# A change to a kernel

A Trainium2 kernel in raw Bass. Each change is traced through the code before it is run; then its result is given, and at the end why.

## The inputs

From the reference program:

~~~python
D_MODEL = 2048
BATCH = 1
SEQ = 256
DEPTH = 1
GRID_W = 64
CTX_LEN = 256
RET_HEADS = 4
RET_DK = 256
RET_DV = 256
GLA_HEADS = 4
GLA_DK = 128
GLA_DV = 256
GLA_LOW_RANK = 16
GLA_GATE_NORM = 16.0
CHUNK = 64
D_FF = ((8 * D_MODEL // 3 + 255) // 256) * 256
ROPE_BASE = 10000.0
EPS = 1e-6
RET_QK = RET_HEADS * RET_DK
RET_VW = RET_HEADS * RET_DV
GLA_KW = GLA_HEADS * GLA_DK
GLA_VW = GLA_HEADS * GLA_DV
SPLIT_SIZES = (RET_QK, RET_VW, GLA_KW, GLA_VW, 2 * GLA_LOW_RANK,
               RET_QK, RET_VW, GLA_KW, GLA_VW, D_MODEL, D_MODEL)
N_CTX_COLS = RET_QK + RET_VW + GLA_KW + GLA_VW + 2 * GLA_LOW_RANK
D_IN = sum(SPLIT_SIZES)
kernel_name = 'hybrid_retention_gla_block'
_drawn_inputs = setup_inputs
def setup_inputs(seed: int = 0) -> dict:
    key = jax.random.key(seed)
    ks = jax.random.split(key, 24)
    f32 = jnp.float32
    def nrm(k, shape, scale):
        return jax.random.normal(k, shape, f32) * scale
    ret_init = np.log(-np.log(1.0 - np.exp(np.linspace(np.log(1.0 / 32), np.log(1.0 / 512), RET_HEADS))))
    ret_decay = jnp.asarray(ret_init, f32)[None, None, :] + nrm(ks[10], (DEPTH, 2, RET_HEADS), 0.05)
    return {
        'x': nrm(ks[0], (BATCH, SEQ, D_MODEL), 1.0),
        'c': nrm(ks[1], (BATCH, D_MODEL), 1.0),
        'ctx': nrm(ks[2], (BATCH, CTX_LEN, D_MODEL), 1.0),
        'c_ctx': nrm(ks[3], (D_MODEL,), 1.0),
        'w_mod': nrm(ks[4], (DEPTH, D_MODEL, 6 * D_MODEL), 0.5 * D_MODEL ** -0.5),
        'b_mod': nrm(ks[5], (DEPTH, 6 * D_MODEL), 0.01),
        'norm_mix_pre': 1.0 + nrm(ks[6], (DEPTH, D_MODEL), 0.05),
        'norm_mix_post': 1.0 + nrm(ks[7], (DEPTH, D_MODEL), 0.05),
        'norm_ffn_pre': 1.0 + nrm(ks[8], (DEPTH, D_MODEL), 0.05),
        'norm_ffn_post': 1.0 + nrm(ks[9], (DEPTH, D_MODEL), 0.05),
        'w_in': nrm(ks[11], (DEPTH, D_MODEL, D_IN), D_MODEL ** -0.5),
        'ret_decay': ret_decay,
        'gla_a_up': nrm(ks[12], (DEPTH, 2, GLA_LOW_RANK, GLA_KW), GLA_LOW_RANK ** -0.5),
        'gla_a_bias': nrm(ks[13], (DEPTH, 2, GLA_KW), 0.01),
        'ret_gn': 1.0 + nrm(ks[14], (DEPTH, RET_VW), 0.05),
        'gla_gn': 1.0 + nrm(ks[15], (DEPTH, GLA_VW), 0.05),
        'w_up_ret': nrm(ks[16], (DEPTH, RET_VW, D_MODEL), RET_VW ** -0.5),
        'w_up_gla': nrm(ks[17], (DEPTH, GLA_VW, D_MODEL), GLA_VW ** -0.5),
        'w_out': nrm(ks[18], (DEPTH, D_MODEL, D_MODEL), D_MODEL ** -0.5),
        'ffn_w_gate': nrm(ks[19], (DEPTH, D_MODEL, D_FF), D_MODEL ** -0.5),
        'ffn_w_up': nrm(ks[20], (DEPTH, D_MODEL, D_FF), D_MODEL ** -0.5),
        'ffn_w_down': nrm(ks[21], (DEPTH, D_FF, D_MODEL), D_FF ** -0.5),
    }
def setup_inputs(seed=0):
    import zlib
    import numpy as np
    out = dict(_drawn_inputs(seed))
    spreads = {}
    factors = {'b_mod': 3.098,
     'norm_mix_post': 3.506,
     'norm_ffn_pre': 2.85,
     'norm_ffn_post': 3.806,
     'gla_a_bias': 8.0,
     'ret_gn': 5.467,
     'gla_gn': 5.275}
    for name, (base, spread) in spreads.items():
        noise = np.random.default_rng([zlib.crc32(name.encode()), seed]).standard_normal(out[name].shape)
        drawn = base * np.exp(spread * noise) if base else spread * noise
        out[name] = __import__('jax').numpy.asarray(drawn.astype(out[name].dtype))
    for name, factor in factors.items():
        out[name] = (out[name] * factor).astype(out[name].dtype)
    return out
~~~

## The kernel

This version passes the check below. Parts that the changes do not touch are left out, as marked.

~~~python
import math
from contextlib import ExitStack
import numpy as np
import concourse.bass as bass
from concourse import mybir
F32 = mybir.dt.float32
F32R = mybir.dt.float32r
U8 = mybir.dt.uint8
ALU = mybir.AluOpType
ACT = mybir.ActivationFunctionType
AX_X = mybir.AxisListType.X
P = 128
D = 2048
KT = D // P
L = 256
MT = L // P
N = 512
RH, RDK = 4, 256
# ... lines 19 to 31 left out
MOD_BLOCKS = 8
QUARTERS = 4
# ... lines 34 to 43 left out
    before = (s < np.arange(L + 1)[None, :]).astype(f).reshape(MT, P, L + 1).transpose(1, 0, 2)
    after = (s > np.arange(L)[None, :]).astype(f).reshape(MT, P, L).transpose(1, 0, 2)
# ... lines 46 to 56 left out
def build(nc, x, c, ctx_in, c_ctx, w_mod, b_mod, norm_mix_pre, norm_mix_post, norm_ffn_pre, norm_ffn_post,
# ... lines 58 to 65 left out
    with ExitStack() as ctx:
# ... lines 67 to 75 left out
        def S(name):
            if name not in sems:
                sems[name] = ctx.enter_context(nc.semaphore(name))
            return sems[name]
# ... lines 80 to 83 left out
        h_hi = keep("h_hi", [P, KT, L], F32R)
        h_lo = keep("h_lo", [P, KT, L], F32R)
        stage_off = cursor[0]
        stage = keep("stage", [P, 4, N])
        ident = keep("ident", [P, P])
        ones = keep("ones", [P, 1])
        rope = keep("rope", [P, 2, MT, P])
        before = keep("before", [P, MT, L + 1])
        after = keep("after", [P, MT, L])
# ... lines 93 to 100 left out
        mod_t = keep("mod_t", [P, 32, 2])
        scale1 = keep("scale1", [P, 2, KT])
# ... lines 103 to 107 left out
        rstd = keep("rstd", [P, 4])
# ... lines 109 to 115 left out
        def reg(name, shape, kb, dt=F32):
            return at(name, shape, dt, base + kb * K)
        xn = at("xn", [P, 4, D], F32, h_off)
        xr_t = reg("xr_t", [P, KT, 4 * P], 0)
        acc = reg("acc", [P, 4, D], 0)
        hc_hi = reg("hc_hi", [P, KT, L], 32, F32R)
        hc_lo = reg("hc_lo", [P, KT, L], 48, F32R)
# ... lines 123 to 163 left out
        up_t = reg("up_t", [P, 2, MT, N], 40)
        mg = reg("mg", [P, MT, N], 48)
        y = reg("y", [P, MT, D], 54)
# ... lines 167 to 173 stand in the diff
        hid_n = reg("hid_n", [P, MT, N], 88)
        sg = at("sg", [P, MT, N], F32, stage_off)
        g2w = at("g2w", [P, D], F32, stage_off)
        y2 = at("y2", [P, MT, D], F32, h_off)
        hs2 = at("hs2", [P, MT, D], F32, h_off + 16 * K)
# ... lines 179 to 182 left out
        def bank(b, n=1):
            return psf[:, b * N:(b + n) * N]
# ... lines 185 to 187 left out
        stored = [S(f"stage_stored{b}") for b in range(4)]
# ... lines 189 to 202 left out
        opening += [("ctx", QUARTERS - 1, e) for e in range(2)]
        mod_end = [opening.index(("mod", n, 7)) for n in range(MOD_BLOCKS)]
# ... lines 205 to 213 left out
        def _(sp):
# ... lines 215 to 222 left out
            sp.dma_start(ident[:, :], k_ident).then_inc(S("rows_landed"), 16)
# ... lines 224 to 228 left out
            for at_, (kind, n, j) in enumerate(opening):
# ... lines 230 to 233 left out
                if kind == "mod":
                    slot(at_, 0, w_mod_k, 2 * j, (n % 2) * D + (n // 2) * N)
# ... lines 236 to 267 left out
            for m in range(MT):
                for n in range(OUT_BLOCKS):
                    sp.wait_ge(S("final_ready"), OUT_BLOCKS * m + n + 1)
# ... lines 271 to 276 stand in the diff
                pool.dma_start(rows2[r0:r0 + n, :], v.rearrange("(r q) -> r q", q=P)).then_inc(S("rows2_landed"), 16)
            pool.dma_start(take[:, :], k_take).then_inc(S("rows2_landed"), 16)
# ... lines 279 to 287 left out
            pool.tensor_tensor(rstd[:, :], ssq[:, :], minus_half[:, :], ALU.pow).then_inc(S("rstd_ready"), 1)
# ... lines 289 to 292 left out
            pool.wait_ge(S("gate_rows_set"), 2)
            for d in range(2):
# ... lines 295 to 300 stand in the diff
            pool.dma_start(gkc[:, :, :], pc_t[:, :, C_GK:C_GK + GH * GDK]).then_inc(S("gkc_landed"), 16)
            for d in range(2):
# ... lines 303 to 307 left out
            pool.tensor_scalar(lg[:, :], lg[:, :], -1.0, None, ALU.mult).then_inc(S("lg_ready"), 1)
# ... lines 309 to 311 left out
            for h in range(RH):
                if h > 0:
                    pool.wait_ge(S("dist_sum"), h)
                pool.tensor_scalar(d_tmp[:, :, :], dist[:, 1, :, :], lg[:, RH + h:RH + h + 1], None, ALU.mult)\
                    .then_inc(S("dist_part"), 1)
                pool.tensor_scalar(dmat[:, h, 2:4, :], dist[:, 0, :, :], lg[:, h:h + 1], None, ALU.mult)\
                    .then_inc(S("dist_part"), 1)
                pool.wait_ge(S("dist_part"), 2 * h + 2)
                pool.tensor_tensor(dmat[:, h, 2:4, :], dmat[:, h, 2:4, :], d_tmp[:, :, :], ALU.add)\
# ... lines 321 to 323 left out
            def add_ctx_decay(h):
                pool.wait_ge(S("dctx_exp"), h + 1)
                pool.tensor_tensor(dmat[:, h, 0:2, :], dmat[:, h, 0:2, :], d_ctx[:, h, :, :], ALU.add)\
# ... lines 327 to 349 left out
            def head(i, last):
                pool.wait_ge(S("r_qk_landed"), i * 32 + 32)
                for n, t in enumerate((r_q, r_k)):
                    a, b = t[:, :, 0:P], t[:, :, P:2 * P]
                    for e, (u, f) in enumerate(((a, 0), (b, 1), (a, 1), (b, 0))):
                        pool.tensor_tensor(r_tmp[:, e, :, :], u, rope[:, f, :, :], ALU.mult)\
                            .then_inc(S("rope_prod"), 1)
                    pool.wait_ge(S("rope_prod"), i * 8 + (4 * n + 4))
                    pool.tensor_tensor(a, r_tmp[:, 0, :, :], r_tmp[:, 1, :, :], ALU.subtract).then_inc(S("rope_ready"), 1)
                    pool.tensor_tensor(b, r_tmp[:, 2, :, :], r_tmp[:, 3, :, :], ALU.add).then_inc(S("rope_ready"), 1)
# ... lines 360 to 377 left out
                if not last:
                    pool.wait_ge(S("r_o_done"), i + 1)
                    pool.wait_ge(S("g_o_done"), i + 1)
                    load_v(i + 1)
# ... lines 382 to 387 stand in the diff
            for b, blocks in ((0, 10), (1, 10), (2, 9), (3, 9)):
                pool.wait_ge(stored[b], 16 * blocks)
# ... lines 390 to 395 left out
            pool.wait_ge(stored[2], 16 * 10)
            pool.wait_ge(stored[3], 16 * 10)
# ... lines 398 to 405 stand in the diff
            pool.wait_ge(S("gla_head_done"), RH + 1)
            pool.wait_ge(S("ret_head_done"), RH + 1)
            pool.wait_ge(stored[2], 16 * 12)
            pool.wait_ge(stored[3], 16 * 12)
            pool.wait_ge(stored[0], 16 * 14)
            pool.wait_ge(stored[1], 16 * 14)
            pool.dma_start(gate_s[:, 0, :, :], px_t[:, :, C_GATE_A:C_GATE_A + N]).then_inc(S("gate_landed0"), 16)
            pool.dma_start(gate_s[:, 1, :, :], px_t[:, :, C_GATE_A + D:C_GATE_A + D + N]).then_inc(S("gate_landed1"), 16)
            pool.wait_ge(stored[2], 16 * 14)
            pool.wait_ge(stored[3], 16 * 14)
            pool.wait_ge(stored[0], 16 * 15)
            pool.wait_ge(stored[1], 16 * 15)
            with pool.Fori(0, OUT_BLOCKS - 1) as i:
                for g in range(2):
                    pool.wait_ge(S(f"gate_used{g}"), i + 1)
                    pool.dma_start(gate_s[:, g, :, :], px_t[:, :, bass.ds(i * N + (C_GATE_A + g * D + N), N)])\
                        .then_inc(S(f"gate_landed{g}"), 16)
            pool.wait_ge(w_used, S_OUT)
            pool.dma_start(hs[:, :, :], x.rearrange("(m p) n -> p m n", p=P)).then_inc(S("res_landed"), 16)
            pool.dma_start(g1w[:, :], gwd[0:1, :].broadcast_to([P, D])).then_inc(S("res_landed"), 16)
            pool.wait_ge(S("ssy_ready"), 2)
            pool.tensor_tensor(rstd[:, 0:MT], ssq[:, 0:MT], minus_half[:, 0:MT], ALU.pow).then_inc(S("rstd_ready"), 1)
            for m in range(MT):
                pool.wait_ge(S("hs_ready"), m + 1)
                pool.dma_start(hsd[m * P:(m + 1) * P, :], hs[:, m, :]).then_inc(S("hs_stored"), 16)
            pool.wait_ge(S("ssh_ready"), 1)
            pool.tensor_tensor(rstd[:, 2:4], ssq[:, 2:4], minus_half[:, 0:MT], ALU.pow).then_inc(S("rstd_ready"), 1)
# ... lines 433 to 436 left out
            pool.dma_start(g2w[:, :], gwd[1:2, :].broadcast_to([P, D])).then_inc(S("end_landed"), 16)
            pool.wait_ge(S("ssy_ready"), 4)
            pool.tensor_tensor(rstd[:, 0:MT], ssq[:, 0:MT], minus_half[:, 0:MT], ALU.pow).then_inc(S("rstd_ready"), 1)
# ... lines 440 to 448 stand in the diff
                if isinstance(s, int):
                    s, j = 0, s + j
# ... lines 451 to 455 left out
                act.activation(w_hi[:, j % SPLIT, :, :], raw[:, j % RAW, :, :], ACT.Copy).then_inc(w_high, 1)
            def stage_ctx(b, group):
                act.wait_ge(w_used, b * 8 + (S_CTX + 8))
                for m in range(4):
                    if not isinstance(b, int) or b > 0:
                        act.wait_ge(stored[m], b * 16)
                    act.activation(stage[:, m, :], bank(4 * group + m), ACT.Copy).then_inc(staged[m], 1)
            def store_ctx(b):
                for m in range(4):
                    act.wait_ge(staged[m], b + 1)
                    act.dma_start((px if m < 2 else pc)[m % 2 * P:(m % 2 + 1) * P, bass.ds(b * N, N)], stage[:, m, :])\
                        .then_inc(stored[m], 16)
            def store_lat(i, t):
                for m in range(2):
                    b = 2 * (t % 2) + m
                    act.wait_ge(staged[b], i + (CTX_BLOCKS + t // 2 + 1))
                    act.dma_start(px[m * P:(m + 1) * P, bass.ds(i * (2 * N) + (C_RQ + t * N), N)], stage[:, b, :])\
                        .then_inc(stored[b], 16)
            def stage_lat(i, t):
                act.wait_ge(w_used, i * 16 + (S_LAT + 8 * (t + 1)))
                for m in range(2):
                    b = 2 * (t % 2) + m
                    act.wait_ge(stored[b], i * 16 + 16 * (CTX_BLOCKS + t // 2))
                    act.activation(stage[:, b, :], bank(b), ACT.Copy).then_inc(staged[b], 1)
            def load_chunk(i, n, g, k):
                if not isinstance(i, int) or n >= 2:
                    act.wait_ge(S("wm_used"), i * 16 + (n - 1))
                act.dma_start(wm[:, n % 2, :], w_mod_k[:, k, bass.ds(i * D + (2 + g) * D, D)])\
# ... lines 484 to 487 left out
            act.activation(c4[:, 0:2, :], csil[:, :].rearrange("p (s k) -> p s k", s=2), ACT.Copy).then_inc(S("cols_ready"), 1)
            act.activation(cols[:, :], bank(7)[:, 0:112], ACT.Copy).then_inc(S("cols_ready"), 1)
            act.wait_ge(S("cols_turned"), 2)
            act.activation(cols2[:, :], bank(6)[:, 0:96], ACT.Copy).then_inc(S("cols_ready"), 1)
            def take_mod_row(n):
                act.wait_ge(w_used, mod_end[n] + 1)
                act.activation(mod_row[:, n, :], bank(4 + n % 2)[0:4, :], ACT.Copy).then_inc(S("mod_row_ready"), 1)
            def high_pair(k):
                act.wait_ge(S("h1_ready"), k // 2 + 1)
                act.activation(h_hi[:, k:k + 2, :], xr_t[:, k:k + 2, 0:L], ACT.Copy)
                act.activation(hc_hi[:, k:k + 2, :], xr_t[:, k:k + 2, L:2 * L], ACT.Copy).then_inc(S("h1_hi"), 1)
            for s in range(len(opening)):
# ... lines 500 to 508 left out
                if s in (8, 9):
                    act.wait_ge(S("rstd_ready"), 1)
                    for m in (2 * (s - 8),):
                        act.activation(xn[:, m, :], xn[:, m, :], ACT.Copy, scale=rstd[:, m:m + 1]).then_inc(S("x_scaled"), 1)
                if s in XR_AT:
                    k = 2 * XR_AT.index(s) + 1
                    act.wait_ge(S("x_turned"), k + 1)
# ... lines 516 to 524 stand in the diff
            high_pair(KT - 2)
            act.wait_ge(S("mod_cols_done"), MOD_BLOCKS)
            load_chunk(0, 0, 0, 0)
# ... lines 528 to 552 left out
            act.activation(ga_hi[:, :, :], ga_w[:, :, :], ACT.Copy).then_inc(S("ga_hi_ready"), 1)
            def at_pre(p):
                if p == 3:
# ... lines 556 to 563 stand in the diff
                        act.activation(t, bank(4, 4), ACT.Abs).then_inc(S("la_step"), 1)
                    else:
                        act.wait_ge(S("la_step"), 3 * d + step)
                        if step == 1:
# ... lines 568 to 580 stand in the diff
                if p == 30:
                    act.wait_ge(S("gw_turned"), 1)
                    act.activation(gw_rows[:, :], bank(5)[0:2 * KT, 0:P], ACT.Copy).then_inc(S("gw_rows_ready"), 1)
                if p in (34, 38, 42, 46):
# ... lines 585 to 589 left out
                    act.activation(dmat[:, h, 0:2, :], dist[:, 2, :, :], ACT.Exp, scale=lg[:, h:h + 1])
                    act.activation(d_ctx[:, h, :, :], dist[:, 3, :, :], ACT.Exp, scale=lg[:, RH + h:RH + h + 1])\
# ... lines 592 to 607 left out
            with act.Fori(0, RH) as i:
                for p in range(16):
# ... lines 610 to 613 left out
                    if p == 1:
                        act.wait_ge(S("g_qk_turned"), i + 1)
                        act.activation(g_qkt[:, 0, :], bank(6)[:, 0:L], ACT.Copy, scale=GDK ** -0.5)\
                            .then_inc(S("g_qkt_ready"), 1)
                        act.activation(g_qkt[:, 1, :], bank(6)[:, L:2 * L], ACT.Copy).then_inc(S("g_qkt_ready"), 1)
# ... lines 619 to 635 left out
                    if p == 7:
                        act.wait_ge(S("r_qk_turned"), i + 1)
                        act.activation(r_qt[:, :, :], bank(5).rearrange("p (f n) -> p f n", f=2), ACT.Copy,
                                       scale=RDK ** -0.5).then_inc(S("r_qkt_ready"), 1)
# ... lines 640 to 650 left out
            for g in range(2):
                act.wait_ge(S("ret_head_done" if g == 0 else "gla_head_done"), RH + 1)
                act.activation(o_hi[:, g, :, :], o_t[:, g, :, :], ACT.Copy).then_inc(S("o_hi_ready"), 1)
            def turn_merged(n):
                act.wait_ge(S("turned"), n + 1)
                act.activation(h_hi[:, bass.ds(n * 4, 4), :], bank(4, 2).rearrange("p (q n) -> p q n", q=4), ACT.Copy)\
# ... lines 657 to 689 left out
                split(S_FFN, j)
            square_y(OUT_BLOCKS - 1, junk, S_FFN, 0)
            for m in range(MT):
# ... lines 693 to 701 stand in the diff
                    .then_inc(S("turned_hi"), 1)
            def ffn_block(s, n, prev):
                for j in range(16):
                    if prev is None and j < 8:
# ... lines 706 to 708 left out
                        for e in range(2):
                            k = 2 * j + e
                            act.activation(h2f[:, j % 2, e, :], bank(4 + j % 4)[:, e * L:(e + 1) * L], ACT.Identity,
                                           scale=mod2[:, 1, k:k + 1], bias=mod2[:, 0, k:k + 1]).then_inc(S("h2f_ready"), 1)
                        act.wait_ge(S("h2f_ready"), 2 * j + 2)
                        act.activation(h_hi[:, 2 * j:2 * j + 2, :], h2f[:, j % 2, :, :], ACT.Copy).then_inc(S("h2_hi_ready"), 1)
# ... lines 715 to 737 left out
        def _(dve):
            def split(s, j):
# ... lines 740 to 742 left out
                dve.tensor_tensor(w_lo[:, j % SPLIT, :, :], raw[:, j % RAW, :, :],
                                  w_hi[:, j % SPLIT, :, :].bitcast(F32), ALU.subtract).then_inc(w_low, 1)
            def add_chunk(i, n, g, k):
# ... lines 746 to 748 left out
                if k == 0:
                    dve.tensor_scalar(a, wm[:, b, :], csil[:, k:k + 1], None, ALU.mult).then_inc(S("wm_used"), 1)
                else:
                    dve.wait_ge(S("wm_used"), i * 16 + n)
                    dve.scalar_tensor_tensor(out=a, in0=wm[:, b, :], scalar=csil[:, k:k + 1], in1=a,
                                             op0=ALU.mult, op1=ALU.add).then_inc(S("wm_used"), 1)
# ... lines 755 to 757 left out
            dve.tensor_tensor(c4[:, 2:4, :], csil[:, :].rearrange("p (s k) -> p s k", s=2), c4[:, 0:2, :].bitcast(F32),
                              ALU.subtract).then_inc(S("c4_ready"), 1)
            def modulate(q):
                dve.wait_ge(S("cols_ready"), 3)
                dve.wait_ge(S("mod_cols_done"), 2 * q + 2)
                for a in range(2):
                    k = slice(a * KT + 4 * q, a * KT + 4 * q + 4)
                    dve.tensor_tensor(mod_t[:, k, :], bank(6)[:, 0:64].rearrange("p (k s) -> p k s", s=2)[:, k, :],
                                      cols[:, 80:112].rearrange("p (k o) -> p k o", o=1)[:, k, :].broadcast_to([P, 4, 2]),
                                      ALU.add).then_inc(S("mod_ready"), 1)
                dve.wait_ge(S("mod_ready"), 2 * q + 2)
                for e in range(2):
                    dve.scalar_tensor_tensor(out=scale1[:, e, 4 * q:4 * q + 4], in0=mod_t[:, KT + 4 * q:KT + 4 * q + 4, e],
# ... lines 771 to 788 stand in the diff
                    dve.tensor_scalar(ssq[:, :], ssq[:, :], 1.0 / D, EPS, ALU.mult, ALU.add).then_inc(S("ssq_ready"), 1)
                if s == 14:
                    dve.wait_ge(S("consts_landed"), 16 * 5)
                    dve.tensor_copy(mask[:, :, :], mask_f[:, :, :]).then_inc(S("mask_ready"), 1)
                if s in (9, 10):
                    dve.wait_ge(S("rstd_ready"), 1)
                    for m in (2 * (s - 9) + 1,):
                        dve.tensor_scalar(xn[:, m, :], xn[:, m, :], rstd[:, m:m + 1], None, ALU.mult)\
                            .then_inc(S("x_scaled_odd"), 1)
                if s in XR_AT:
# ... lines 799 to 822 stand in the diff
                split(S_CTX + 8, j)
            with dve.Fori(0, 2) as i:
# ... lines 825 to 831 left out
                split(S_CTX + 48, j)
            dve.wait_ge(S("ga_hi_ready"), 1)
# ... lines 834 to 847 stand in the diff
                if p == 28:
                    dve.wait_ge(S("mod2_done"), 4)
                    m = bank(4)[:, 0:64]
                    dve.tensor_tensor(mod2[:, :, :], m[:, KT:3 * KT].rearrange("p (a k) -> p a k", a=2),
                                      cols2[:, KT:3 * KT].rearrange("p (a k) -> p a k", a=2), ALU.add)\
                        .then_inc(S("mod2_step"), 1)
                    for d, (a, b) in enumerate(((0, 64), (48, 80))):
                        dve.tensor_tensor(gw_cols[:, d, :], m[:, a:a + KT], cols2[:, a:a + KT], ALU.add)\
                            .then_inc(S("mod2_step"), 1)
                    dve.wait_ge(S("mod2_step"), 3)
                    dve.scalar_tensor_tensor(out=mod2[:, 1, :], in0=mod2[:, 1, :], scalar=1.0, in1=cols[:, 3 * KT:4 * KT],
                                             op0=ALU.add, op1=ALU.mult).then_inc(S("mod2_step"), 1)
                    dve.tensor_tensor(gw_cols[:, :, :], gw_cols[:, :, :],
                                      cols2[:, 64:96].rearrange("p (a k) -> p a k", a=2), ALU.mult)\
# ... lines 862 to 869 left out
            def exponents(i, first):
                for e in range(4):
# ... lines 872 to 879 left out
                    dve.tensor_tensor(q[:, :, 1, :], view(0, 1)[:, :, 1, :], mid(0), ALU.subtract)
                    dve.tensor_tensor(q[:, :, 0, :], mid(1), view(1, 0)[:, :, 0, :], ALU.subtract)
                    dve.tensor_tensor(k[:, :, 0, :], mid(0), view(0, 1)[:, :, 0, :], ALU.subtract)
                    last = dve.tensor_tensor(k[:, :, 1, :], view(1, 0)[:, :, 1, :], mid(1), ALU.subtract)
# ... lines 884 to 907 left out
            with dve.Fori(0, RH) as i:
                for p in range(16):
                    if p == 0:
                        exponents(i, 0)
                        dve.tensor_tensor(g_st[:, 1:2, :], cum[:, 1, bass.ds(i, 1), L:L + 1].broadcast_to([P, 1, L]),
                                          cum[:, 1, bass.ds(i, 1), 0:L], ALU.subtract).then_inc(S("g_st_arg"), 1)
                    if p == 3:
# ... lines 915 to 920 left out
                        dve.tensor_tensor(g_a[:, 0:2, :], bank(7)[:, 0:L].rearrange("p (a n) -> p a n", a=2),
                                          ident[:, :].rearrange("p (o n) -> p o n", o=1).broadcast_to([P, 2, P]),
                                          ALU.mult).then_inc(S("g_diag_ready"), 1)
# ... lines 924 to 960 left out
                    if p == 12:
                        dve.wait_ge(S("r_silu"), i + 1)
                        for m in range(MT):
                            dve.scalar_tensor_tensor(out=r_g[:, m, :], in0=bank(4)[:, m * RDK:(m + 1) * RDK],
                                                     scalar=mv[:, 0, m, 0:1], in1=r_g[:, m, :],
                                                     op0=ALU.subtract, op1=ALU.mult).then_inc(S("r_centred"), 1)
# ... lines 967 to 979 left out
                    if p == 14:
                        dve.wait_ge(S("r_on_turned"), i + 1)
                        dve.tensor_tensor(o_t[:, 0, bass.ds(i * 2, 2), :], bank(5).rearrange("p (a n) -> p a n", a=2),
                                          cols[:, bass.ds(i * 2 + 64, 2)].rearrange("p (a o) -> p a o", o=1)
                                          .broadcast_to([P, 2, L]), ALU.mult).then_inc(S("ret_head_done"), 1)
                    if p == 15:
                        dve.wait_ge(S("g_on_turned"), i + 1)
                        dve.tensor_tensor(o_t[:, 1, bass.ds(i * 2, 2), :], bank(7).rearrange("p (a n) -> p a n", a=2),
                                          cols[:, bass.ds(i * 2 + 72, 2)].rearrange("p (a o) -> p a o", o=1)
                                          .broadcast_to([P, 2, L]), ALU.mult).then_inc(S("gla_head_done"), 1)
# ... lines 990 to 994 left out
            def merge(j, n):
                if j in (0, 4):
# ... lines 997 to 999 left out
                    dve.tensor_tensor(up_t[:, g, :, :], bank(2 - 2 * g, 2).rearrange("p (m n) -> p m n", m=MT),
                                      gate_s[:, g, :, :], ALU.mult).then_inc(S(f"gate_used{g}"), 1)
                if j == 4:
                    dve.wait_ge(S("gate_used0"), n + 1)
                    dve.wait_ge(S("gate_used1"), n + 1)
                    dve.tensor_tensor(mg[:, :, :], up_t[:, 0, :, :], up_t[:, 1, :, :], ALU.add).then_inc(S("mg_ready"), 1)
                if j == 6:
                    hh = bass.ds(n * 4, 4)
                    dve.wait_ge(S("turned_hi"), n + 1)
                    dve.tensor_tensor(h_lo[:, hh, :], bank(4, 2).rearrange("p (q n) -> p q n", q=4),
                                      h_hi[:, hh, :].bitcast(F32), ALU.subtract).then_inc(S("turned_lo"), 1)
# ... lines 1011 to 1016 left out
            def scale_y(n, yy, w, first):
# ... lines 1018 to 1023 left out
                dve.tensor_tensor(yy[:, :, n * N:(n + 1) * N], bank(2 * pair, 2).rearrange("p (m n) -> p m n", m=MT),
                                  w[:, n * N:(n + 1) * N].rearrange("p (o n) -> p o n", o=1).broadcast_to([P, MT, N]),
                                  ALU.mult).then_inc(S("y_scaled"), 1)
# ... lines 1027 to 1036 left out
            def mean_squares(r):
                dve.tensor_reduce(ssq[:, 0:MT], ssy[:, :, :], AX_X, ALU.add).then_inc(S("ssy_ready"), 1)
                dve.wait_ge(S("ssy_ready"), 2 * r - 1)
                dve.tensor_scalar(ssq[:, 0:MT], ssq[:, 0:MT], 1.0 / D, EPS, ALU.mult, ALU.add).then_inc(S("ssy_ready"), 1)
            mean_squares(1)
            dve.wait_ge(S("rstd_ready"), 2)
            dve.wait_ge(S("y_scaled"), OUT_BLOCKS)
            for m in range(MT):
                dve.scalar_tensor_tensor(out=hs[:, m, :], in0=y[:, m, :], scalar=rstd[:, m:m + 1], in1=hs[:, m, :],
# ... lines 1046 to 1051 stand in the diff
                    dve.wait_ge(S("silu_ready"), n + 1)
                    dve.tensor_tensor(hid_n[:, :, :], bank(0, 2).rearrange("p (m n) -> p m n", m=MT), sg[:, :, :], ALU.mult)\
                        .then_inc(S("hid_n_ready"), 1)
                if j == 6:
                    hh = bass.ds(n * 4, 4)
                    dve.wait_ge(S("turned_hi"), n + (OUT_BLOCKS + 1))
                    dve.tensor_tensor(hid_lo[:, hh, :], bank(4, 2).rearrange("p (q n) -> p q n", q=4),
                                      hid_hi[:, hh, :].bitcast(F32), ALU.subtract).then_inc(S("turned_lo"), 1)
            for j in range(16):
                if j < 8:
                    dve.wait_ge(S("h2_hi_ready"), j + 1)
                    dve.tensor_tensor(h_lo[:, 2 * j:2 * j + 2, :], h2f[:, j % 2, :, :],
                                      h_hi[:, 2 * j:2 * j + 2, :].bitcast(F32), ALU.subtract).then_inc(S("h2_lo_ready"), 1)
# ... lines 1065 to 1079 left out
            dve.wait_ge(S("rstd_ready"), 4)
            dve.wait_ge(S("y_scaled"), 2 * OUT_BLOCKS)
            for m in range(MT):
                for n in range(OUT_BLOCKS):
                    t = y2[:, m, n * N:(n + 1) * N]
                    dve.scalar_tensor_tensor(out=t, in0=t, scalar=rstd[:, m:m + 1], in1=hs2[:, m, n * N:(n + 1) * N],
                                             op0=ALU.mult, op1=ALU.add).then_inc(S("final_ready"), 1)
        @block.tensor
        def _(pe):
# ... lines 1089 to 1105 left out
            pe.transpose(bank(7)[:, 0:112], rows[0:112, :], ident[0:112, 0:112]).then_inc(S("cols_turned"), 1)
            pe.wait_ge(S("rows2_landed"), 16 * 4)
            pe.transpose(bank(6)[:, 0:96], rows2[:, :], ident[0:96, 0:96]).then_inc(S("cols_turned"), 1)
# ... lines 1109 to 1120 left out
            for s, (kind, n, j) in enumerate(opening):
# ... lines 1122 to 1131 left out
                else:
                    pe.wait_ge(S("h1_lo"), 2 * n + j + 1)
                    if n == 0 and j == 0:
                        pe.wait_ge(S("xr_ready_odd"), KT // 2)
                        pe.wait_ge(S("xr_ready"), KT // 2)
                    products(s, 0, 4 * n + 2 * j, KT - 1, CTX, 0)
                if s + 5 in XR_AT:
# ... lines 1139 to 1142 left out
                    for k in (2 * XR_AT.index(s + 5), 2 * XR_AT.index(s + 5) + 1):
                        if k >= 4:
                            pe.wait_ge(S("xr_ready_odd" if k % 2 else "xr_ready"), (k - 4) // 2 + 1)
                        for m in range(4):
                            last = pe.transpose(bank(k % 4)[:, m * P:(m + 1) * P], xn[:, m, k * P:(k + 1) * P], ident[:, :])
                        last.then_inc(S("x_turned"), 1)
                if s - 2 in mod_end and s < mod_end[-1]:
                    take_mod_columns(mod_end.index(s - 2))
                if s == mod_end[-1]:
# ... lines 1152 to 1157 left out
            pe.wait_ge(S("mod_ready"), 2 * QUARTERS)
# ... lines 1159 to 1165 left out
            for n, (hi, lo) in enumerate(((h_hi, h_lo), (hc_hi, hc_lo))):
                o = bank(4)[0:2 * LOW, n * L:(n + 1) * L]
                for k in range(KT):
                    pe.matmul(o, ga_hi[:, k, :], hi[:, k, :], start=k == 0, stop=False)
                    pe.matmul(o, ga_hi[:, k, :], lo[:, k, :], start=False, stop=False)
# ... lines 1171 to 1178 stand in the diff
                        pe.wait_ge(S("la_ready"), 1)
# ... lines 1180 to 1187 stand in the diff
                    for h in range(GH):
                        for m in range(MT):
# ... lines 1190 to 1197 stand in the diff
                            t = (after if d == 0 else before)[:, m, q * P:(q + 1) * P]
                            last = pe.matmul(bank(4 + 2 * d + q), t, la[:, d, 2 + m, :], start=m == 0, stop=m == MT - 1)
                    last.then_inc(S("ctx_sums_done"), 1)
# ... lines 1201 to 1208 left out
                if p == 29:
                    pe.wait_ge(S("mod2_step"), 5)
                    pe.transpose(bank(5)[0:2 * KT, 0:P], gw_cols[:, :, :].rearrange("p a k -> p (a k)"), ident[:, :])\
# ... lines 1212 to 1224 left out
            def at_head(i, p):
                if p == 0:
                    pe.wait_ge(S("g_qk_landed"), i * 32 + 32)
                    for a, t in enumerate((g_q, g_k)):
                        for m in range(MT):
                            last = pe.transpose(bank(6)[:, a * L + m * P:a * L + (m + 1) * P], t[:, m, :], ident[:, :])
# ... lines 1231 to 1336 left out
            def turn_columns(src, ready, freed, n):
# ... lines 1338 to 1340 left out
                for q in range(4):
                    for m in range(MT):
                        last = pe.transpose(bank(4, 2)[:, q * L + m * P:q * L + (m + 1) * P],
                                            src[:, m, q * P:(q + 1) * P], ident[:, :])
# ... lines 1345 to 1360 left out
            for n in range(OUT_BLOCKS):
# ... lines 1362 to 1365 left out
                for j in range(8):
                    if n == 0 and j in (0, 6):
                        pe.wait_ge(S("turned_lo"), 3 if j == 0 else 4)
                    products(S_OUT + 8 * n, j, 2 * j, KT - 1, LAT, 2 * (1 - n % 2))
                    if n == 0 and j == 2:
# ... lines 1371 to 1383 stand in the diff
                    if prev is not None:
                        pe.wait_ge(S("silu_ready" if g == 0 else "hid_n_ready"), n)
# ... lines 1386 to 1428 left out
~~~

## The check

Each version is built for the chip and then run in the instruction-level simulator with its race detector on. The run must end, and the outputs must be finite and agree with the reference within bounds. A version can fail by a data race, a semaphore race, a deadlock, NaN or inf, wrong values, a read of memory that it has not written, or a refusal by the build. The simulator fills memory that was never written with NaN and refuses most reads of bytes that still belong to an earlier tile.

## Change 1, to the kernel above

~~~diff
--- before.py
+++ after.py
@@ -167,7 +167,7 @@
         hs = reg("hs", [P, MT, D], 0)
         g1w = reg("g1w", [P, D], 16)
         junk = reg("junk", [P, D], 24)
-        h2n = reg("h2n", [P, MT, D], 32)
+        diag = reg("diag", [P, MT, P], 32)
         h2f = reg("h2f", [P, 2, 2, L], 48)
         hid_hi = reg("hid_hi", [P, FF_BLOCKS * 4, L], 0, F32R)
         hid_lo = reg("hid_lo", [P, FF_BLOCKS * 4, L], 44, F32R)
@@ -271,6 +271,18 @@
                     sp.dma_start(out[m * P:(m + 1) * P, n * N:(n + 1) * N], y2[:, m, n * N:(n + 1) * N])\
                       .then_inc(S("out_stored"), 16)
             sp.wait_ge(S("out_stored"), 16 * MT * OUT_BLOCKS)
+        def scale_pair(eng, k0):
+            for k in (k0, k0 + 1):
+                for e in range(2):
+                    t = xr_t[:, k, e * L:(e + 1) * L]
+                    last = eng.tensor_scalar(t, t, scale1[:, e, k:k + 1], mod_t[:, k, e:e + 1], ALU.mult, ALU.add)
+            last.then_inc(S("h1_ready"), 1)
+        def low_pair(eng, k):
+            eng.wait_ge(S("h1_hi"), k // 2 + 1)
+            for e, (lo, hi) in enumerate(((h_lo, h_hi), (hc_lo, hc_hi))):
+                last = eng.tensor_tensor(lo[:, k:k + 2, :], xr_t[:, k:k + 2, e * L:(e + 1) * L],
+                                         hi[:, k:k + 2, :].bitcast(F32), ALU.subtract)
+            last.then_inc(S("h1_lo"), 1)
         @block.gpsimd
         def _(pool):
             for r0, n, v in ((0, 64, b_mod[2 * D:6 * D]), (64, 16, norm_mix_post), (80, 16, norm_ffn_post)):
@@ -295,6 +307,13 @@
                 pool.dma_start(a_up[d * LOW:(d + 1) * LOW, d, :], gla_a_up[d]).then_inc(S("a_up_landed"), 16)
             pool.dma_start(a_up[2 * LOW:2 * LOW + 1, :, :], gla_a_bias.rearrange("(a d) n -> a d n", a=1))\
                 .then_inc(S("a_up_landed"), 16)
+            pool.wait_ge(S("xr_ready"), KT // 2)
+            pool.wait_ge(S("xr_ready_odd"), KT // 2)
+            for q in range(QUARTERS - 1):
+                pool.wait_ge(S("scale1_ready"), 2 * q + 2)
+                for k in (4 * q, 4 * q + 2):
+                    scale_pair(pool, k)
+                    low_pair(pool, k)
             for m in range(4):
                 pool.wait_ge(stored[m], 16 * 5)
             pool.wait_ge(S("ga_done"), 1)
@@ -382,6 +401,8 @@
                     pool.wait_ge(S("r_on_turned"), i + 1)
                     load_r_gate(i + 1)
                     pool.wait_ge(S("g_on_turned"), i + 1)
+                    pool.wait_ge(stored[0], 16 * 11)
+                    pool.wait_ge(stored[1], 16 * 11)
                     load_g_gate(i + 1)
             for h in range(RH - 1):
                 add_ctx_decay(h)
@@ -398,8 +419,6 @@
             load_g_gate(0)
             add_ctx_decay(RH - 1)
             pool.wait_ge(S("gw_stored"), 16)
-            pool.wait_ge(stored[0], 16 * 11)
-            pool.wait_ge(stored[1], 16 * 11)
             with pool.Fori(0, RH - 1) as i:
                 head(i, False)
             head(RH - 1, True)
@@ -440,9 +459,10 @@
         def chunk_of(n):
             return n // KT, n % KT
         def late_chunk(p):
-            return 48 + 2 * (p // 3) + p % 3 if p % 3 < 2 and p < 24 else None
+            return 48 + CHUNK_AT.index(p) if p in CHUNK_AT else None
+        CHUNK_AT = [0, 1, 2, 3, 4, 5, 6, 9, 10, 11, 12, 15, 16, 17, 18, 21]
         XR_AT = list(range(15, 23))
-        H1_AT = [mod_end[n] + 7 for n in (1, 3, 5)]
+        H1_AT = [mod_end[n] + 5 for n in (1, 3, 5)]
         @block.scalar
         def _(act):
             def split(s, j):
@@ -516,9 +536,9 @@
                     act.activation(xr_t[:, k, :], bank(k % 4), ACT.Copy).then_inc(S("xr_ready_odd"), 1)
                 if s - 5 in mod_end:
                     take_mod_row(mod_end.index(s - 5))
-                for e in (1, 2):
+                for e in (2, 5):
                     if s - e in H1_AT:
-                        high_pair(4 * H1_AT.index(s - e) + 2 * (e - 1))
+                        high_pair(4 * H1_AT.index(s - e) + 2 * (e // 5))
                 split(s, 0)
             take_mod_row(MOD_BLOCKS - 1)
             high_pair(KT - 4)
@@ -556,8 +576,8 @@
                     act.wait_ge(S("ga_done"), 1)
                     act.wait_ge(S("gate_rows_set"), 2)
                     act.activation(al_t[0:2 * LOW, :], bank(4)[0:2 * LOW, :], ACT.Copy).then_inc(S("al_ready"), 1)
-                if p in (5, 6, 7, 9, 10, 11):
-                    d, step = divmod(p - 5, 4)
+                if p in (5, 6, 7, 11, 12, 13):
+                    d, step = divmod(p - 5, 6)
                     t = la[:, d, :, :].rearrange("p m n -> p (m n)")
                     if step == 0:
                         act.wait_ge(S("z_done"), d + 1)
@@ -568,13 +588,13 @@
                             act.activation(t, t, ACT.Exp, scale=-1.0).then_inc(S("la_step"), 1)
                         else:
                             act.activation(t, t, ACT.Ln, bias=1.0).then_inc(S("la_step"), 1)
-                if p in (13, 14):
-                    d = p - 13
+                if p in (16, 17):
+                    d = p - 16
                     act.wait_ge(S("sums_done"), d + 1)
                     act.activation(cum[:, d, :, :], bank(4, 4).rearrange("p (h n) -> p h n", h=GH)[:, :, 0:L + 1],
                                    ACT.Copy).then_inc(S("cum_ready"), 1)
-                if p in (15, 16):
-                    d = p - 15
+                if p in (18, 19):
+                    d = p - 18
                     act.wait_ge(S("ctx_sums_done"), d + 1)
                     act.activation(kw[:, d, :, :], bank(4 + 2 * d, 2).rearrange("p (m n) -> p m n", m=MT), ACT.Exp,
                                    scale=1.0 / GATE_NORM).then_inc(S("kw_exp"), 1)
@@ -693,9 +713,6 @@
                 act.wait_ge(S("hs_ready"), m + 1)
                 act.wait_ge(S("square"), 4 + m)
                 act.activation(junk[:, :], hs[:, m, :], ACT.Square, accum_out=ssq[:, 2 + m:3 + m]).then_inc(S("square"), 1)
-            act.wait_ge(S("rstd_ready"), 3)
-            for m in range(MT):
-                act.activation(h2n[:, m, :], hs[:, m, :], ACT.Copy, scale=rstd[:, 2 + m:3 + m]).then_inc(S("h2n_ready"), 1)
             def turn_hidden(n):
                 act.wait_ge(S("turned"), n + (OUT_BLOCKS + 1))
                 act.activation(hid_hi[:, bass.ds(n * 4, 4), :], bank(4, 2).rearrange("p (q n) -> p q n", q=4), ACT.Copy)\
@@ -771,18 +788,6 @@
                                              scalar=1.0, in1=cols[:, 2 * KT + 4 * q:2 * KT + 4 * q + 4],
                                              op0=ALU.add, op1=ALU.mult).then_inc(S("scale1_ready"), 1)
                 dve.wait_ge(S("scale1_ready"), 2 * q + 2)
-            def scale_pair(k0):
-                for k in (k0, k0 + 1):
-                    for e in range(2):
-                        t = xr_t[:, k, e * L:(e + 1) * L]
-                        last = dve.tensor_scalar(t, t, scale1[:, e, k:k + 1], mod_t[:, k, e:e + 1], ALU.mult, ALU.add)
-                last.then_inc(S("h1_ready"), 1)
-            def low_pair(k):
-                dve.wait_ge(S("h1_hi"), k // 2 + 1)
-                for e, (lo, hi) in enumerate(((h_lo, h_hi), (hc_lo, hc_hi))):
-                    last = dve.tensor_tensor(lo[:, k:k + 2, :], xr_t[:, k:k + 2, e * L:(e + 1) * L],
-                                             hi[:, k:k + 2, :].bitcast(F32), ALU.subtract)
-                last.then_inc(S("h1_lo"), 1)
             for s in range(len(opening)):
                 if s == 8:
                     dve.wait_ge(S("square"), 4)
@@ -799,24 +804,15 @@
                     k = 2 * XR_AT.index(s)
                     dve.wait_ge(S("x_turned"), k + 1)
                     dve.tensor_copy(xr_t[:, k, :], bank(k % 4)).then_inc(S("xr_ready"), 1)
-                if s == H1_AT[0]:
-                    dve.wait_ge(S("xr_ready"), KT // 2)
-                    dve.wait_ge(S("xr_ready_odd"), KT // 2)
-                for e in range(3):
-                    if s - e in H1_AT:
-                        q = H1_AT.index(s - e)
-                        if e == 0:
-                            modulate(q)
-                        if e < 2:
-                            scale_pair(4 * q + 2 * e)
-                        if e > 0:
-                            low_pair(4 * q + 2 * (e - 1))
+                if s in H1_AT:
+                    modulate(H1_AT.index(s))
                 split(s, 0)
             modulate(QUARTERS - 1)
-            scale_pair(KT - 4)
-            scale_pair(KT - 2)
-            low_pair(KT - 4)
-            low_pair(KT - 2)
+            dve.wait_ge(S("h1_lo"), KT // 2 - 2)
+            for k in (KT - 4, KT - 2):
+                scale_pair(dve, k)
+            for k in (KT - 4, KT - 2):
+                low_pair(dve, k)
             dve.wait_ge(S("h1_lo"), KT // 2)
             for j in range(8):
                 add_chunk(0, j, 0, j)
@@ -834,14 +830,14 @@
             dve.tensor_tensor(ga_lo[:, :, :], ga_w[:, :, :], ga_hi[:, :, :].bitcast(F32), ALU.subtract)\
                 .then_inc(S("ga_lo_ready"), 1)
             def at_pre(p):
-                if p in (8, 12):
-                    d = (p - 8) // 4
+                if p in (8, 14):
+                    d = (p - 8) // 6
                     t = la[:, d, :, :].rearrange("p m n -> p (m n)")
                     dve.wait_ge(S("la_step"), 3 * d + 3)
                     dve.scalar_tensor_tensor(out=t, in0=bank(4, 4), scalar=0.0, in1=t, op0=ALU.min, op1=ALU.subtract)\
                         .then_inc(S("la_ready"), 1)
-                if p in (16, 17):
-                    d = p - 16
+                if p in (19, 20):
+                    d = p - 19
                     dve.wait_ge(S("kw_exp"), d + 1)
                     dve.wait_ge(S("gkc_landed"), 16)
                     dve.tensor_tensor(kw[:, d, :, :], kw[:, d, :, :], gkc[:, :, :], ALU.mult).then_inc(S("kw_ready"), 1)
@@ -1046,6 +1042,9 @@
                                          op0=ALU.mult, op1=ALU.add).then_inc(S("hs_ready"), 1)
             dve.wait_ge(S("square"), 4 + MT)
             dve.tensor_scalar(ssq[:, 2:4], ssq[:, 2:4], 1.0 / D, EPS, ALU.mult, ALU.add).then_inc(S("ssh_ready"), 1)
+            dve.wait_ge(S("rstd_ready"), 3)
+            for m in range(MT):
+                dve.tensor_scalar(diag[:, m, :], ident[:, :], rstd[:, 2 + m:3 + m], None, ALU.mult).then_inc(S("diag_ready"), 1)
             def hidden(j, n):
                 if j == 4:
                     dve.wait_ge(w_used, n * 16 + (S_FFN + 16))
@@ -1171,8 +1170,8 @@
                     last = pe.matmul(o, ga_lo[:, k, :], hi[:, k, :], start=False, stop=k == KT - 1)
             last.then_inc(S("ga_done"), 1)
             def at_pre(p):
-                if p in (4, 8):
-                    d = (p - 4) // 4
+                if p in (4, 10):
+                    d = (p - 4) // 6
                     pe.wait_ge(S("al_ready"), 1)
                     pe.wait_ge(S("a_up_landed"), 48)
                     if d == 1:
@@ -1180,8 +1179,8 @@
                     for m in range(4):
                         last = pe.matmul(bank(4 + m), al_t[:, m * P:(m + 1) * P], a_up[:, d, :], start=True, stop=True)
                     last.then_inc(S("z_done"), 1)
-                if p in (12, 13):
-                    d = p - 12
+                if p in (15, 16):
+                    d = p - 15
                     pe.wait_ge(S("la_ready"), 2)
                     if d == 1:
                         pe.wait_ge(S("cum_ready"), 1)
@@ -1190,8 +1189,8 @@
                             last = pe.matmul(bank(4 + h)[:, 0:L + 1], la[:, d, m, h * GDK:(h + 1) * GDK],
                                              before[:, m, :], start=m == 0, stop=m == MT - 1)
                     last.then_inc(S("sums_done"), 1)
-                if p in (14, 15):
-                    d = p - 14
+                if p in (17, 18):
+                    d = p - 17
                     pe.wait_ge(S("cum_ready"), 2)
                     for q in range(MT):
                         for m in range(MT):
@@ -1371,13 +1370,13 @@
                         turn_columns(mg, "mg_ready", None, OUT_BLOCKS - 1)
             for j in range(8):
                 if j == 0:
-                    pe.wait_ge(S("h2n_ready"), MT)
+                    pe.wait_ge(S("diag_ready"), MT)
                 if j >= 4:
                     pe.wait_ge(S("h2_hi_ready"), j - 3)
                 for e in range(2):
                     for m in range(MT):
-                        last = pe.transpose(bank(4 + j % 4)[:, e * L + m * P:e * L + (m + 1) * P],
-                                            h2n[:, m, (2 * j + e) * P:(2 * j + e + 1) * P], ident[:, :])
+                        last = pe.matmul(bank(4 + j % 4)[:, e * L + m * P:e * L + (m + 1) * P],
+                                         hs[:, m, (2 * j + e) * P:(2 * j + e + 1) * P], diag[:, m, :], start=True, stop=True)
                 last.then_inc(S("h2_turned"), 1)
             def ffn_block(s, n, prev):
                 for g in range(2):
~~~

### Trace

1. The diff in order.
 - `h2n` [P,2,2048] at 32K becomes `diag` [P,2,128] at 32K.
 - `scale_pair` and `low_pair` become shared helpers taking an engine. They touch `xr_t`, `h_lo`, `hc_lo`, `h1_ready`, `h1_hi` and `h1_lo`.
 - Pool gains three quarters of that work, after waits on `xr_ready`, `xr_ready_odd` and `scale1_ready`.
 - The `stored[0]`/`stored[1]` wait of 16*11 moves from before the head loop into `head`, ahead of `load_g_gate(i + 1)`.
 - `late_chunk` uses the list `CHUNK_AT`, and `H1_AT` moves from +7 to +5.
 - ACT's `high_pair` offsets become 2 and 5.
 - The p numbers of the `la`, sums, `cum` and `kw` chain shift on ACT, DVE and PE.
 - ACT loses the `h2n` writes. DVE keeps only the last quarter of scaling and gains the `diag` writes.
 - PE replaces h2 transposes with matmuls against `diag`.

2. Does moving `modulate` to `mod_end + 5` trap DVE? Sixteen mod entries precede mod_end[1], so it is at least 15; take 15, giving H1_AT[0] = 20. DVE at s = 20 waits `mod_cols_done` 2. PE produces it at step 17 through `s - 2 in mod_end`. At that step PE first transposes k = 14, 15, waiting `xr_ready` and `xr_ready_odd` at (14-4)//2+1 = 6 and (15-4)//2+1 = 6. DVE's sixth copy is at s = 20, printed above `if s in H1_AT`, so it is issued before the block. ACT's sixth is also at s = 20, ahead of `take_mod_row(1)` (s - 5 = 15). There is exactly enough slack. Those copies need `x_turned` 11 and 12, from PE step 15. No cycle forms.

3. Does ACT then starve? At s = 22 it issues its eighth odd copy, then `high_pair(0)` waits `h1_ready` 1. Pool needs `xr_ready` 8 (DVE at s = 22), odd 8 (just issued) and `scale1_ready` 2 (DVE at s = 20). All are reachable. With e = 2, 2*(2//5) = 0 and with e = 5 it is 2, so the pairs are 0,2; 4,6; 8,10. After the loop come 12 and 14. Pool's order scale(0), low(0), scale(2), low(2) matches ACT's order.

4. PE's ctx(n, 1) needs `h1_lo` 2n+2, which now depends on ACT step mod_end+10, formerly mod_end+9. The positions of the ctx entries and the value of SPLIT are in lines left out. The printed part puts only the last quarter at the end, after the mods. No printed line shows a cycle.

5. Are the shared semaphores raced? Pool makes `h1_ready` 1 to 6 and `h1_lo` 1 to 6. DVE makes 7 and 8 of each, after `dve.wait_ge(S("h1_lo"), KT // 2 - 2)`, that is 6. Pool's sixth `h1_lo` follows its sixth `h1_ready` through `h1_hi`. Every threshold therefore has one possible set of increments.

6. Bytes of the moved scaling. DVE no longer waits for ACT's odd rows of `xr_t`; its `h1_lo` 6 carries Pool's wait on `xr_ready_odd`. `xn` lies at `h_off`, where `h_hi` and `h_lo` also lie. ACT's first `h_hi` write follows `h1_ready`, hence both xr waits, hence all `x_turned` transposes. `scale1` and `mod_t` for quarter q are complete at `scale1_ready` 2q+2, because DVE waited `mod_ready` first. Later modulates write other columns.

7. Pool's own hazard: the Trainium skill's GPSIMD page warns that consecutive Pool instructions are not a barrier between cores. Here `low_pair` reads the same partitions and additionally waits `h1_hi`, which follows `h1_ready`. The last-of-four increment is enough, since each core does its shares in order and completion needs all eight. Operands are all SBUF, pointer scalars are both fp32, and nothing touches PSUM. Pool writes an F32R tile here; the Trainium skill does not say anything against it.

8. Could Pool be held before reaching this loop? It waits `gate_rows_set` 2. The increments of `gate_rows_set` are in lines left out, so this is not judged further. The following waits, `stored[m]` 5 and `ga_done`, come later than `h1_lo` 8 anyway.

9. The moved wait. Query columns start at C_RQ: ret q is blocks 0,1, ret gate 2,3, gla q 4, gla gate 5,6. Taking seven ctx blocks from 3616 columns, block 5 gives `stored[2]` = 7+3 = 10 and block 6 gives `stored[0]` = 7+4 = 11. `load_g_gate(0)` follows the wait for 10. Heads 2 and 3 lie in block 6, and the 11 wait now stands directly before `load_g_gate(i + 1)`. Retention gates and gla q were covered by 9 and 10. Waiting later only reduces blocking.

10. `CHUNK_AT` has 7 + 4 + 4 + 1 = 16 entries, so chunks 48 to 63 each occur once, ending at p = 21 rather than 22. The call sites are left out. Both users take the same function, and the order of chunks is unchanged.

11. The gate chain. PE p = 4, 10 gives d = 0, 1; ACT 5,6,7 and 11,12,13 give divmod (0,0..2) and (1,0..2); DVE 8, 14 give d = 0, 1. PE at 10 waits `la_ready` 1 (DVE 8) before reusing banks 4 to 7. Sums at PE 15, 16 need `la_ready` 2 (DVE 14). PE 16 needs `cum_ready` 1 from ACT 16, which needs `sums_done` 1 from PE 15. PE 17 needs `cum_ready` 2 from ACT 17. Then PE 17, 18, ACT 18, 19, DVE 19, 20. From sums on, every item moved by three. The next printed user of bank 4 is DVE at 28; the PE matmuls filling it are left out.

12. The FFN replacement. Output [f, t] = sum over tokens of hs[token, f] * diag[token, t] = hs[t, f] * rstd[t], the same layout as the transpose. Both operands are fp32 with K = M = N = 128. Each bank takes four matmuls in disjoint 128-column ranges, each with `start=True`. The PSUM page says this clears bits and not data, and each is a one-matmul group, so nothing is lost.

13. Ordering there. DVE waits `rstd_ready` 3, which Pool gives after `ssh_ready` 1, which DVE has already issued: no cycle. `hs` writes are complete because DVE waited `square` 4+MT and ACT had waited `hs_ready`. PE waits `diag_ready` 2, which carries ACT's completed squares and therefore its earlier reads of banks 4 to 7. `diag` occupies 1 KiB of the former `h2n` bytes, under the same `rstd_ready` 3 wait and with all S_OUT products behind `y_scaled`.

14. PE now reads `hs` directly, and `hid_hi` overlays it from 0. `turn_hidden(0)` waits `turned` OUT_BLOCKS+1, a later PE instruction, and the TensorE page says matmuls complete in program order. `hid_hi` reaches `diag` at 32K only at n = 8. ACT's removed `rstd_ready` wait served only its `h2n` reads; `h2f` still feeds from PE's banks.

15. Weighing: no printed place fails. The riskiest new access is Pool's `low_pair` write of `h_lo` over the old `xn` bytes, closed by `pool.wait_ge(S("xr_ready_odd"), KT // 2)` and its even partner. The tightest schedule point is step 2, with zero slack but no cycle. Residual doubt sits in the unseen ctx positions and the unseen mod2 matmuls. The forecast is a pass.

Verdict before the run: it passes the check (chance of passing: 80 in 100).

### Result

The version passed the check.

## Why change 1 passed

A near version deadlocked:

~~~text
DeadlockException: Deadlock detected!
simulate(): machine quiescent with 39 timeline(s) still parked — deadlock:
  core 0 I-1106: parked on SemWait { wait: SyncWait { sync_type: semaphore, id: 135, ant_name: Some("xr_ready"), wait_mode: sem_ge_imm, wait_value: Some(8), wait_reg: None }, receive_overhead_ns: 8 }
  core 0 I-1509: parked on SemWait { wait: SyncWait { sync_type: semaphore, id: 138, ant_name: Some("h1_ready"), wait_mode: sem_ge_imm, wait_value: Some(1), wait_reg: None }, receive_overhead_ns: 8 }
[cut]
~~~

From that version to this one:

~~~diff
--- before.py
+++ after.py
@@ -805,7 +805,4 @@
                     dve.wait_ge(S("x_turned"), k + 1)
                     dve.tensor_copy(xr_t[:, k, :], bank(k % 4)).then_inc(S("xr_ready"), 1)
-                if s == H1_AT[0]:
-                    dve.wait_ge(S("xr_ready"), KT // 2)
-                    dve.wait_ge(S("xr_ready_odd"), KT // 2)
                 if s in H1_AT:
                     modulate(H1_AT.index(s))
~~~

The easiest place to break is the early `modulate`. `H1_AT` moves from `mod_end[n] + 7` to `mod_end[n] + 5`, while DVE's eighth even `xr_t` copy stays at s = 22, the last entry of `XR_AT`.

The near version kept `dve.wait_ge(S("xr_ready"), KT // 2)` under `if s == H1_AT[0]`. Only DVE raises `xr_ready`, so if that step comes before 22, DVE waits for 8 with its own eighth copy still behind the wait. With `mod_end[1]` = 15 the step is 20 and only six copies have been issued. `opening` is partly left out, but the old kernel's passing wait needs at least 15 and this deadlock needs less than 17.

The message names a wait for `xr_ready` 8 and one for `h1_ready` 1, without engines. DVE and Pool both print the first wait. The second is likely ACT's `high_pair(0)`, starved because Pool never scales.

In the unchanged kernel the step was `mod_end[1] + 7`, and the copy stands above the wait in the same step. Here `pool.wait_ge(S("xr_ready"), KT // 2)`, with Pool's waits on `xr_ready_odd` and `scale1_ready`, guards Pool's first reads, so DVE reaches s = 22.

The rule comes from the code and the message: an engine that runs its stream in order must not wait for its own later increment.

On a chip. No chip run of this version is shown, and a pass in the simulator leaves that open.

The trace in hindsight. The forecast was right. Steps 2 and 3 decided it: step 2 lets DVE pass its early `modulate`, and step 3 places the eighth even copy at s = 22 with the wait for 8 on Pool. They did not spell out that the same wait on DVE would block itself.

Step 2 is false in "Sixteen mod entries precede mod_end[1]": fifteen precede it, and it is the sixteenth. Its "at least 15" stands. Step 14 is false in "its `h2n` reads": the removed ACT activations read `hs` and `rstd` and wrote `h2n`. That the wait served only them stands.

Steps 2, 4, 8, 10 and 11 rested on left-out lines in part, and step 9 took seven context blocks as a guess. The pass settles, for this simulator run, the doubts about the ctx positions and the matmuls that fill bank 4.

To carry over. When a step that contains a wait is moved earlier in an engine's own loop, count how many increments that same engine has issued by then; a wait for its own later increment must not stay ahead of that increment: it can go, stand behind that increment as in the unchanged kernel, or move to the engine that consumes the data.
